# A change to a kernel

A Trainium2 kernel in raw Bass. Each change is traced through the code before it is run; then its result is given, and at the end why.

## The inputs

From the reference program:

~~~python
D_MODEL = 1024
BATCH = 1
SEQ = 2048
DEPTH = 1
SSM_WIDTH = D_MODEL // 2
SSM_GROUP = 16
SSM_GROUPS = SSM_WIDTH // SSM_GROUP
SSM_STATE = 64
SB_HEAD_DIM = 64
SB_WIDTH = D_MODEL // 2
SB_HEADS = SB_WIDTH // SB_HEAD_DIM
MIX_WIDTH = SSM_WIDTH + SB_WIDTH
IN_WIDTH = SSM_WIDTH + 3 * SB_WIDTH
Q_BLOCK = 128
MEM_LEN = 256
XA_HEADS = 4
XA_HEAD_DIM = 128
XA_WIDTH = XA_HEADS * XA_HEAD_DIM
D_FF = 4 * D_MODEL
NORM_EPS = 1e-6
DT_MIN = 1e-3
DT_MAX = 1e-1
kernel_name = "hymba_s5_stickbreaking_block"
_drawn_inputs = setup_inputs
def setup_inputs(seed: int = 0) -> dict:
    key = jax.random.key(seed)
    ks = jax.random.split(key, 32)
    def nrm(k, shape, scale):
        return jax.random.normal(k, shape, jnp.float32) * scale
    def gain(k, shape):
        return 1.0 + 0.01 * jax.random.normal(k, shape, jnp.float32)
    L = DEPTH
    n = jnp.arange(SSM_STATE, dtype=jnp.float32)
    return {
        "x": nrm(ks[0], (BATCH, SEQ, D_MODEL), 1.0),
        "mem": nrm(ks[1], (BATCH, MEM_LEN, D_MODEL), 1.0),
        "g_mix": gain(ks[2], (L, D_MODEL)),
        "w_in": nrm(ks[3], (L, D_MODEL, IN_WIDTH), D_MODEL ** -0.5),
        "ssm_a_re": -0.5 + 0.01 * jax.random.normal(ks[4], (L, SSM_GROUPS, SSM_STATE), jnp.float32),
        "ssm_a_im": jnp.pi * n + 0.01 * jax.random.normal(ks[5], (L, SSM_GROUPS, SSM_STATE), jnp.float32),
        "ssm_log_dt": jax.random.uniform(ks[6], (L, SSM_GROUPS), jnp.float32, math.log(DT_MIN), math.log(DT_MAX)),
        "ssm_b_re": nrm(ks[7], (L, SSM_GROUPS, SSM_STATE, SSM_GROUP), (2 * SSM_GROUP) ** -0.5),
        "ssm_b_im": nrm(ks[8], (L, SSM_GROUPS, SSM_STATE, SSM_GROUP), (2 * SSM_GROUP) ** -0.5),
        "ssm_c_re": nrm(ks[9], (L, SSM_GROUPS, SSM_GROUP, SSM_STATE), 0.5),
        "ssm_c_im": nrm(ks[10], (L, SSM_GROUPS, SSM_GROUP, SSM_STATE), 0.5),
        "ssm_d": nrm(ks[11], (L, SSM_WIDTH), 1.0),
        "ssm_w_glu": nrm(ks[12], (L, SSM_WIDTH, SSM_WIDTH), SSM_WIDTH ** -0.5),
        "sb_g_q": gain(ks[13], (L, SB_HEAD_DIM)),
        "sb_g_k": gain(ks[14], (L, SB_HEAD_DIM)),
        "g_out_ssm": gain(ks[15], (L, SSM_WIDTH)),
        "g_out_sb": gain(ks[16], (L, SB_WIDTH)),
        "w_out": nrm(ks[17], (L, MIX_WIDTH, D_MODEL), MIX_WIDTH ** -0.5),
        "g_xa": gain(ks[18], (L, D_MODEL)),
        "g_mem": gain(ks[19], (L, D_MODEL)),
        "xa_w_q": nrm(ks[20], (L, D_MODEL, XA_WIDTH), D_MODEL ** -0.5),
        "xa_w_kv": nrm(ks[21], (L, D_MODEL, 2 * XA_WIDTH), D_MODEL ** -0.5),
        "xa_g_q": gain(ks[22], (L, XA_HEAD_DIM)),
        "xa_g_k": gain(ks[23], (L, XA_HEAD_DIM)),
        "xa_w_o": nrm(ks[24], (L, XA_WIDTH, D_MODEL), XA_WIDTH ** -0.5),
        "g_mlp": gain(ks[25], (L, D_MODEL)),
        "w_up": nrm(ks[26], (L, D_MODEL, D_FF), D_MODEL ** -0.5),
        "w_down": nrm(ks[27], (L, D_FF, D_MODEL), D_FF ** -0.5),
    }
def setup_inputs(seed=0):
    import zlib
    import numpy as np
    out = dict(_drawn_inputs(seed))
    spreads = {}
    factors = {'g_mix': 6.438,
     'ssm_a_re': 8.0,
     'sb_g_q': 8.0,
     'sb_g_k': 8.0,
     'g_out_ssm': 8.0,
     'g_out_sb': 8.0,
     'g_xa': 8.0,
     'g_mem': 8.0,
     'xa_g_q': 8.0,
     'xa_g_k': 8.0,
     'g_mlp': 7.411}
    for name, (base, spread) in spreads.items():
        noise = np.random.default_rng([zlib.crc32(name.encode()), seed]).standard_normal(out[name].shape)
        drawn = base * np.exp(spread * noise) if base else spread * noise
        out[name] = __import__('jax').numpy.asarray(drawn.astype(out[name].dtype))
    for name, factor in factors.items():
        out[name] = (out[name] * factor).astype(out[name].dtype)
    return out
~~~

## The kernel

This version passes the check below. Parts that the changes do not touch are left out, as marked.

~~~python
import math
from contextlib import ExitStack, contextmanager
from concourse import mybir
F32 = mybir.dt.float32
F32R = mybir.dt.float32r
BF16 = mybir.dt.bfloat16
I32 = mybir.dt.int32
ALU = mybir.AluOpType
ACT = mybir.ActivationFunctionType
AX_X = mybir.AxisListType.X
P = 128
BANK = 512
D_MODEL = 1024
SEQ = 2048
SSM_WIDTH = 512
SSM_GROUP = 16
SSM_GROUPS = 32
SSM_STATE = 64
HEADS = 8
HEAD = 64
SB_WIDTH = HEADS * HEAD
MEM = 256
# ... lines 23 to 25 left out
D_FF = 4096
EPS = 1e-6
KC = D_MODEL // P
SUB = P // SSM_GROUP
CHUNKS = SEQ // SUB
DMA = 16
class Tally:
    def __init__(self, sem, per, lead=2):
        self.sem, self.per, self.lead = sem, per, lead
# ... lines 35 to 39 left out
def semaphores(nc, prefix):
    used = []
    def sem(name):
        used.append(nc.alloc_semaphore(name=prefix + name))
        return used[-1]
    yield sem
    nc.clear_and_free_semaphores(used)
    nc.all_engine_barrier()
class Chain:
    def __init__(self, eng, sem):
        self.eng, self.sem, self.base, self.n = eng, sem, 0, 0
    def begin(self, base):
# ... lines 52 to 87 left out
class ScanInputs:
    LOADS = 12
    def __init__(self, sem, small, spare, early, a_re, a_im, log_dt, b_re, b_im, c_re, c_im):
        G, PC, C = SSM_GROUPS, SSM_STATE, SSM_GROUP
        self.G, self.PC = G, PC
        self.a, self.log_dt, self.b, self.c = (a_re, a_im), log_dt, (b_re, b_im), (c_re, c_im)
        self.sem = sem
        self.params_in = sem("params_in")
        flat = spare[:, :, :].rearrange("p a f -> p (a f)")
        self.b_in = flat[:, 0:2 * G * C].rearrange("p (x g c) -> p x g c", x=2, c=C)
        self.c_rows = flat[:, 2 * G * C:2 * G * C + 12 * PC].rearrange("p (s x q) -> p s x q", s=4, x=3)
        self.a_rows = flat[0:G, 2 * G * C + 12 * PC:2 * G * C + 16 * PC].rearrange("p (x y q) -> p x y q", x=2, y=2)
        self.dt = small[:, 3 * P:3 * P + G]
        self.sgn = small[:, 3 * P + G:3 * P + G + 1]
        places = early[:, :, :].rearrange("p a f -> p (a f)")
        self.used = 0
        def home(*shape):
            size = math.prod(shape)
            place = places[:, self.used:self.used + size]
            self.used += size
            return place
        self.lam = home(2, G).rearrange("p (x g) -> p x g", g=G)
        self.num = home(16, G).rearrange("p (n g) -> p n g", g=G)
        self.abar = home(2, G).rearrange("p (x g) -> p x g", g=G)
        self.coef = home(2, G).rearrange("p (x g) -> p x g", g=G)
        self.pw = home(SUB + 1, 2, G).rearrange("p (n x g) -> p n x g", x=2, g=G)
        self.rho = home(G)
        self.turn8, self.turn64, self.turn128 = [home(2, G).rearrange("p (x g) -> p x g", g=G) for _ in range(3)]
        self.unit = home(4, G).rearrange("p (n g) -> p n g", g=G)
        later = home(2, G, C)
        self.cross = later[:, 0:2 * SUB * G].rearrange("p (n x g) -> p n x g", x=2, g=G)
        self.bb = later.rearrange("p (x g c) -> p x g c", x=2, c=C)
        self.swap = home(P)
        self.gm_raw = home(P)[0:KC, :]
# ... lines 122 to 132 left out
    def magnitude(self, dve, link):
        num, e, rho = self.num, self.num[:, 3, :], self.rho
# ... lines 135 to 139 left out
    def coefficients(self, dve, link):
        lam, num, abar, coef, sgn, e = self.lam, self.num, self.abar, self.coef, self.sgn, self.num[:, 3, :]
# ... lines 142 to 162 left out
        G, pw, cross = self.G, self.pw, self.cross
# ... lines 164 to 178 left out
        for part, src in enumerate(self.a):
# ... lines 180 to 186 left out
        for part, src in enumerate((self.c[0], self.c[1], self.c[0])):
            sp.dma_start(self.c_rows[:, :, part, :], src.rearrange("(s g) c p -> (g c) s p", s=4)).then_inc(self.params_in, DMA)
def input_projection(nc, spare, early, scan, x, g_mix, w_in, g_q, g_k, u_dram, q_dram, k_dram, v_dram):
    ROWS = 256
    STEPS = SEQ // ROWS
    with ExitStack() as ctx:
        def sb(name, shape, dt=F32):
            return ctx.enter_context(nc.sbuf_tensor("p_" + name, shape, dt))
        def ps(name, shape):
            return ctx.enter_context(nc.psum_tensor("p_" + name, shape, F32))
        sem = ctx.enter_context(semaphores(nc, "p_"))
# ... lines 198 to 261 left out
        def _(sp):
# ... lines 263 to 271 left out
            for n in range(W_PIECES):
# ... lines 273 to 278 left out
                if n == RAW - 1:
                    sp.dma_start(gq_row[:, 0, :], g_q.partition_broadcast(P)).then_inc(gains_in, DMA)
                    sp.dma_start(gq_row[:, 1, :], g_k.partition_broadcast(P)).then_inc(gains_in, DMA)
            def body(c, b, more):
# ... lines 283 to 287 left out
                def store_qk(m):
# ... lines 289 to 291 left out
                    for part, src in enumerate((q_hi, q_lo)):
                        for a in range(2):
                            sp.dma_start(dram[a, part * HEAD:(part + 1) * HEAD, :, row:row + P],
                                         src[a * HEAD:(a + 1) * HEAD, m % 2, :, :]).then_inc(qk_stored[m % 2].sem, DMA)
                def store_v(j):
                    row = c * ROWS + j * P
                    sp.wait_ge(copied.sem, copied.at(c, j + 1))
                    sp.dma_start(v_dram[row:row + P, :], v_out[:, j, :]).then_inc(v_stored[j].sem, DMA)
# ... lines 300 to 317 left out
            sp.wait_ge(scan.params_in, scan.LOADS * DMA)
# ... lines 319 to 321 left out
        def _(pool):
# ... lines 323 to 325 left out
            pool.memset(scan.sgn, 1.0).then_inc(sgn_ready, 1)
            pool.wait_ge(sgn_ready, 1)
            pool.memset(scan.sgn[0:SSM_STATE, :], -1.0).then_inc(sgn_ready, 1)
# ... lines 329 to 337 left out
        def _(act):
# ... lines 339 to 383 left out
            def body(c, b, more):
# ... lines 385 to 391 left out
                if not more:
                    act.wait_ge(angles, 1)
                    act.activation(scan.num[:, 6, :], scan.num[:, 5, :], ACT.Sin).then_inc(sines, 1)
                    act.activation(scan.num[:, 7, :], scan.num[:, 5, :], ACT.Sin, scale=0.5).then_inc(sines, 1)
# ... lines 396 to 414 left out
        def _(dve):
# ... lines 416 to 460 left out
            def body(c, b, more):
# ... lines 462 to 467 left out
                else:
                    dve.wait_ge(lam_turned, 2)
                    dve.wait_ge(scan.params_in, scan.LOADS * DMA)
                    dve.wait_ge(sgn_ready, 2)
                    link(dve.tensor_copy(scan.lam, th_ps[:, 0, 0:2 * SSM_GROUPS].rearrange("p (x g) -> p x g", x=2)))
                    scan.angle(dve, link).then_inc(angles, 1)
# ... lines 474 to 493 left out
        def _(pe):
# ... lines 495 to 517 left out
            def rows_product(c, b, n):
# ... lines 519 to 522 left out
                rows = slice(j * P, (j + 1) * P)
# ... lines 524 to 541 left out
            def body(c, b, more):
                pe.wait_ge(h_hi.sem, h_hi.at(c, 2))
                pe.wait_ge(h_lo.sem, h_lo.at(c, 2))
                if not more:
                    pe.wait_ge(scan.params_in, scan.LOADS * DMA)
                    for part in range(2):
                        pe.transpose(th_ps[:, 0, part * SSM_GROUPS:(part + 1) * SSM_GROUPS],
                                     scan.a_rows[:, part, :, :].rearrange("g a p -> g (a p)"),
                                     ident[0:SSM_GROUPS, 0:SSM_GROUPS]).then_inc(lam_turned, 1)
# ... lines 551 to 569 left out
def W_PIECE(n):
    part = (n // 4 + 1) % 4
    return 2 * (n % 4), slice(part * 512, (part + 1) * 512)
def ACC(parity, n):
    return (10 * parity + n) % 4
def attention_units():
    units = []
    for i in range(SEQ // P):
        tiles = i + 1
        parts = -(-tiles // 4)
        cuts = [tiles * n // parts * P for n in range(parts + 1)]
# ... lines 581 to 587 stand in the diff
    SCALE = HEAD ** -0.5
    WIDE = 512
    UNITS = attention_units()
    SLOTS = [(s, a, *u) for s in range(STEPS) for u in UNITS for a in range(2)]
    N = len(SLOTS)
# ... lines 593 to 595 left out
    with ExitStack() as ctx:
        def sb(name, shape, dt=F32):
            return ctx.enter_context(nc.sbuf_tensor("a_" + name, shape, dt))
        sem = ctx.enter_context(semaphores(nc, "a_"))
        q2, k2_hi, k2_lo = ahead.q2, ahead.k2_hi, ahead.k2_lo
        v = [[sb(f"v{a}{r}", [P, BLOCKS * HEAD // 2]) for r in range(3)] for a in range(2)]
# ... lines 602 to 604 left out
        yt = sb("yt", [P, 4, BANK])
# ... lines 606 to 610 left out
        z_ps = [ctx.enter_context(nc.psum_tensor(f"a_ps_z{b}", [P, WIDE], F32)) for b in range(ZS)]
        wt_ps = [ctx.enter_context(nc.psum_tensor(f"a_ps_wt{b}", [P, BANK], F32)) for b in range(2)]
        y_ps = ctx.enter_context(nc.psum_tensor("a_ps_y", [P, BANK], F32))
        ahead_loaded = sem("ahead_loaded")
        ahead_ys = sem("ahead_ys")
        constants = sem("constants")
        ones_ready = sem("ones_ready")
# ... lines 618 to 624 stand in the diff
        sig_off = sem("sig_off")
        scanned = sem("scanned")
        weighed = sem("weighed")
        turned = sem("turned")
        copied_a = sem("copied_a")
# ... lines 630 to 637 left out
        blocks_of = [s * BLOCKS + i for s, a, i, *_ in SLOTS]
        final_slot = [max(m for m in range(N) if blocks_of[m] == n) for n in range(STEPS * BLOCKS)]
        YS_AT, YS_LAG = [N - 20 + 4 * f for f in range(ahead.NF)], 2
        HIGH_AT, LOW_AT = [N, N + 2, N + 4], [N + 5, N + 6, N + 7]
        block = ctx.enter_context(nc.Block())
# ... lines 643 to 650 left out
        def load_begin(eng, a, cols, done_q, done_k):
            eng.dma_start(q2[a][:, cols].bitcast(F32), q_dram[a, :, cols]).then_inc(done_q, DMA)
            for dst, part in ((k2_hi[a][0], 0), (k2_lo[a][0], 1)):
                for copy in range(2):
                    eng.dma_start(dst[copy * HEAD:(copy + 1) * HEAD, cols].bitcast(F32),
                                  k_dram[a, part * HEAD:(part + 1) * HEAD, cols]).then_inc(done_k, DMA)
        @block.sync
        def _(sp):
            def load_half(s, half):
                cols = slice(half * HALF, (half + 1) * HALF)
                r = (2 * s + half) % 3
                if s > 0:
                    scores_of_q = final_slot[(s - 1) * BLOCKS + (BLOCKS // 2 - 1 if half == 0 else BLOCKS - 1)] + 1
                    wait(sp, scored, scores_of_q)
                for a in range(2):
                    sp.dma_start(q2[a][:, cols].bitcast(F32), q_dram[2 * s + a, :, cols]).then_inc(q_loaded[half], DMA)
                step_out = s - 1 if half else s - 2
                wait(sp, scored, (step_out + 1) * PER_STEP)
                for a in range(2):
                    for dst, part in ((k2_hi[a][r], 0), (k2_lo[a][r], 1)):
                        for copy in range(2):
                            sp.dma_start(dst[copy * HEAD:(copy + 1) * HEAD, :].bitcast(F32),
                                         k_dram[2 * s + a, part * HEAD:(part + 1) * HEAD, cols]).then_inc(k_loaded[half], DMA)
                wait_gathered(sp, (step_out + 1) * PER_STEP)
                for a in range(2):
                    h = 2 * s + a
                    sp.dma_start(v[a][r][:, :].rearrange("p (i d) -> p i d", d=HEAD),
                                 v_dram[cols, h * HEAD:(h + 1) * HEAD].rearrange("(i p) d -> p i d", p=P)).then_inc(v_loaded[half], DMA)
            def store_half(s, half):
                for part in (2 * half, 2 * half + 1):
# ... lines 681 to 687 stand in the diff
                             ).then_inc(v_loaded[0], DMA)
# ... lines 689 to 694 stand in the diff
                if s + 1 < STEPS:
                    load_half(s + 1, 0)
                    load_half(s + 1, 1)
                else:
                    sp.wait_ge(y_stored[0], STEPS * DMA)
                    ahead.load_ys(sp, yt_dram, ahead_ys)
                store_half(s, 1)
            sp.wait_ge(ahead_loaded, ahead.FIRST_LOADS * DMA)
            sp.wait_ge(ahead_ys, DMA)
        @block.gpsimd
        def _(pool):
# ... lines 706 to 712 left out
            for m, (s, a, i, k0, k1, first, last) in enumerate(SLOTS):
                at = SEQ - (i + 1) * P
                pool.wait_ge(scanned, m + 1)
                pool.wait_ge(sig_on, m + 1)
                if m >= WS:
                    pool.wait_ge(turned, first_group[m - WS + 1])
                pool.tensor_tensor(w[m % WS][:, 0:k1 - k0], on[m % ONS][:, 0:k1 - k0],
# ... lines 720 to 726 stand in the diff
                act.wait_ge(scored, m + 1)
                if m >= ONS:
                    act.wait_ge(weighed, m - ONS + 1)
                act.activation(on[m % ONS][:, 0:k1 - k0], z, ACT.Sigmoid, scale=SCALE).then_inc(sig_on, 1)
                act.activation(z, z, ACT.Sigmoid, scale=-SCALE).then_inc(sig_off, 1)
# ... lines 732 to 739 left out
            def ys_high(f):
                act.wait_ge(ahead_ys, DMA)
                act.activation(ahead.ys_hi[:, f, :], ahead.ys[:, f, :], ACT.Copy).then_inc(ahead.ys_high, 1)
            def weights_high(n):
                act.wait_ge(ahead_loaded, ahead.FIRST_LOADS * DMA)
                act.wait_ge(scored, N)
                act.activation(ahead.w_part(0, n), ahead.raw(n), ACT.Copy, scale=ahead.gain_of(n)).then_inc(ahead.w_high, 1)
# ... lines 747 to 758 left out
        def _(dve):
# ... lines 760 to 764 left out
            def scan(m):
                s, a, i, k0, k1, first, last = SLOTS[m]
# ... lines 767 to 785 left out
            def copy_y(m):
                s, a, i, k0, k1, first, last = SLOTS[m]
                if last and a == 1 and i % 2:
                    part = i // 4
                    two = slice((i % 4 - 1) * P, (i % 4 + 1) * P)
                    wait_gathered(dve, m + 1)
                    wait(dve, y_stored[part], s * DMA)
                    dve.tensor_copy(yt[:, part, two], y_ps[:, 0:2 * P]).then_inc(y_copied, 1)
            def ys_low(f):
                dve.wait_ge(ahead.ys_high, f + 1)
                dve.tensor_tensor(ahead.ys_lo[:, f, :], ahead.ys[:, f, :], ahead.ys_hi[:, f, :].bitcast(F32), ALU.subtract
                                  ).then_inc(ahead.ys_low, 1)
            def weights_low(n):
                dve.wait_ge(ahead.w_high, n + 1)
                dve.scalar_tensor_tensor(ahead.w_part(1, n), ahead.raw(n), ahead.gain_of(n), ahead.w_part(0, n).bitcast(F32),
                                         ALU.mult, ALU.subtract).then_inc(ahead.w_split, 1)
            for m in range(N + Y_LAG):
# ... lines 803 to 806 left out
                if m < N:
                    scan(m)
# ... lines 809 to 811 left out
                    weights_low(LOW_AT.index(m))
            for n in range(len(LOW_AT), ahead.W_SB):
                weights_low(n)
        @block.tensor
        def _(pe):
# ... lines 817 to 825 stand in the diff
                wait(pe, scanned, m - ZS + 1)
                c0 = k0
                while c0 < k1:
                    c1 = min(c0 + BANK - (c0 - k0) % BANK, k1, (c0 // HALF + 1) * HALF)
                    r = (2 * s + c0 // HALF) % 3
                    cols = slice(c0 % HALF, c0 % HALF + c1 - c0)
                    out = z_ps[m % ZS][:, c0 - k0:c1 - k0]
                    diagonal = first and c1 == k1
                    opens = (c0 - k0) % BANK == 0
                    closes = c1 == k1 or (c1 - k0) % BANK == 0
                    pe.matmul(out, q2[a][:, i * P:(i + 1) * P], k2_hi[a][r][:, cols], start=opens, stop=False)
                    mm = pe.matmul(out, q2[a][:, i * P:(i + 1) * P], k2_lo[a][r][:, cols], start=False, stop=closes and not diagonal)
                    if diagonal:
                        mm = pe.matmul(z_ps[m % ZS][:, k1 - P - k0:k1 - k0], ident16[:, :], never16[:, :],
                                       start=False, stop=True)
                    c0 = c1
                mm.then_inc(scored, 1)
            def turn(m):
                pe.wait_ge(weighed, m + 1)
                for g in range(first_group[m], first_group[m + 1]):
# ... lines 846 to 852 left out
            def gather(m):
                s, _, i, k0, k1, first, last = SLOTS[m]
                wait_copied(pe, first_group[m + 2] - 1)
                if first:
                    if i in (0, BLOCKS // 2):
                        pe.wait_ge(v_loaded[i // (BLOCKS // 2)], (s + 1) * 2 * DMA)
                    if i % 2 == 0:
                        wait(pe, y_copied, blocks_of[m] // 2)
                tiles = (k1 - k0) // P
                for t in range(tiles):
                    tile = k0 // P + t
                    half, row = tile // (BLOCKS // 2), tile % (BLOCKS // 2)
                    cols = slice(row * HEAD, (row + 1) * HEAD)
                    for a in range(2):
                        mm = pe.matmul(y_ps[a * HEAD:(a + 1) * HEAD, i % 2 * P:(i % 2 + 1) * P], v[a][(2 * s + half) % 3][:, cols],
# ... lines 868 to 871 left out
            for m in range(N + GATHER_LAG):
                if m + LEAD < N:
                    score(m + LEAD)
                if TURN_LAG <= m < N + TURN_LAG:
# ... lines 876 to 882 stand in the diff
    PAIRS = G // 2
    LO = 64
    US, TS, VS, SS, RS = 3, 4, 3, 3, 3
    MT = MEM // P
    H = XA_HEADS
    with ExitStack() as ctx:
        def sb(name, shape, dt=F32):
            return ctx.enter_context(nc.sbuf_tensor("s_" + name, shape, dt))
        def ps(name, shape):
            return ctx.enter_context(nc.psum_tensor("s_ps_" + name, shape, F32))
        sem = scan.sem
        ident = small[:, 2 * P:3 * P]
        swap, gm_raw = scan.swap, scan.gm_raw
        sgn, b_in, c_rows = scan.sgn, scan.b_in, scan.c_rows
# ... lines 897 to 922 stand in the diff
        o_ps = [ps("o", [P, BANK]), v_ps[2]]
        u_flat = u[:, :, :, :].rearrange("p s g n -> p (s g n)")
        mt = u_flat[:, 0:2048].rearrange("p (j f) -> p j f", j=MT)
        memt = u_flat[:, 2048:4096].rearrange("p (k m) -> p k m", k=KC)
        kt = u_flat[:, 4096:5120].rearrange("p (h m) -> p h m", h=H)
        mv = u_flat[:, 5120:6144].rearrange("p (j f) -> p j f", j=MT)
        kn = part[1][:, :, :, :, :].rearrange("p a b c n -> p (a b c n)").rearrange("p (i d) -> p i d", d=XA_HEAD)
        k_junk = part[1][:, :, :, :, :].rearrange("p a b c n -> p (a b c n)")
        k_raw = mat_in[:, :, :].rearrange("p (k a) s -> p k (a s)", k=KC)
# ... lines 932 to 960 left out
        u_in = [sem(f"u_in{i}") for i in range(US)]
# ... lines 962 to 973 left out
        within_in = sem("within_in")
# ... lines 975 to 977 left out
        v_made = sem("v_made")
        tilted_j = sem("tilted_j")
        tilted_v = sem("tilted_v")
        added = sem("added")
        scanned = sem("scanned")
        rotated = sem("rotated")
# ... lines 984 to 990 stand in the diff
            for j in range(MT):
                sp.dma_start(mt[:, j, :], mem[j * P:(j + 1) * P, :]).then_inc(mem_in, DMA)
            def load_u(slab):
                if slab >= US:
                    sp.wait_ge(y_made, 4 * (slab - US + 1))
                for l in range(SUB):
                    sp.dma_start(u[l * C:(l + 1) * C, slab % US, :, :],
                                 u_dram[slab * P:(slab + 1) * P, l, :].rearrange("(g c) n -> c g n", c=C)
                                 ).then_inc(u_in[slab % US], DMA)
            sp.dma_start(gm_raw[:, :], g_mem.rearrange("(k p) -> k p", p=P)).then_inc(gm_in, DMA)
            for n, src in enumerate((g_q, g_k)):
                sp.dma_start(gains[:, n:n + 1], src.rearrange("(p a) -> p a", a=1)).then_inc(gm_in, DMA)
            for half, (dst, done) in enumerate(((k_raw, keys_in), (v_raw, values_in))):
                for k in range(0, KC, 2):
                    sp.dma_start(dst[:, k:k + 2, :], w_kv[k * P:(k + 2) * P, half * XA_WIDTH:(half + 1) * XA_WIDTH].rearrange(
                        "(o p) f -> p o f", p=P)).then_inc(done, DMA)
# ... lines 1007 to 1011 left out
            sp.dma_start(kt_dram, kt).then_inc(kv_stored, DMA)
            sp.dma_start(mv_dram, mv).then_inc(kv_stored, DMA)
# ... lines 1014 to 1017 left out
            for l in range(SUB):
                sp.dma_start(mat_within[l * C:(l + 1) * C, :, l * C:], kern[:, :, 0:P - l * C]).then_inc(within_in, DMA)
            for p in range(PAIRS):
                if p == 4 * (4 - US):
                    load_u(US)
                sp.wait_ge(y_copied, p + 1)
                for i in range(2):
# ... lines 1025 to 1032 stand in the diff
            pool.wait_ge(consts, 2)
            for x, other in ((0, 1), (1, 0)):
                pool.tensor_tensor(swap[:, x * PC:(x + 1) * PC], ident[:, other * PC:(other + 1) * PC],
                                   sgn.to_broadcast([P, PC]), ALU.mult).then_inc(consts, 1)
            for i in range(RS):
# ... lines 1038 to 1043 left out
            def grow(p, level):
                t, m = table[p % TS], LO << level
                pool.wait_ge(part_ready[level], 4 * p + 4)
                by_s, by_c = part[level][:, :, 0, :, :], part[level][:, :, 1, :, :]
# ... lines 1048 to 1072 left out
        def _(act):
# ... lines 1074 to 1089 left out
            def copy_in(n):
# ... lines 1091 to 1093 left out
                act.activation(mat_in[:, groups, :], bank, ACT.Copy).then_inc(in_copied, 1)
# ... lines 1095 to 1116 left out
            def copy_y(p):
                act.wait_ge(y_made, p + 1)
                if p >= 2:
                    act.wait_ge(y_stored[p % 2], p // 2 * 2 * DMA)
# ... lines 1121 to 1134 left out
            for j in range(MT):
                act.wait_ge(values_made, j + 1)
                act.activation(mv[:, j, :], value_ps[j][:, :], ACT.Copy).then_inc(kv_copied, 1)
# ... lines 1138 to 1161 left out
        def _(dve):
# ... lines 1163 to 1252 left out
            def tilt(p):
                t = table[p % TS]
                dve.wait_ge(v_made, p + 1)
# ... lines 1256 to 1265 left out
            def scan(p):
                dve.wait_ge(added, p + 1)
                if p >= SS:
                    dve.wait_ge(rotated, p - SS + 1)
                    dve.wait_ge(rotated_d, p - SS + 1)
# ... lines 1271 to 1275 left out
            def rotate(p):
# ... lines 1277 to 1279 left out
                dve.tensor_tensor(s_sin[p % RS][:, :, 1:CHUNKS], table[p % TS][:, 1, :, 0:CHUNKS - 1],
                                  sigma[p % SS][:, :, 0:CHUNKS - 1], ALU.mult).then_inc(rotated_d, 1)
# ... lines 1282 to 1291 left out
        def _(pe):
# ... lines 1293 to 1333 left out
            def make_v(p):
                if p == 0:
                    pe.wait_ge(in_copied, 3 * G // 4)
                if p % 4 == 0:
                    pe.wait_ge(u_in[p // 4 % US], (p // 4 // US + 1) * SUB * DMA)
# ... lines 1339 to 1347 left out
                mm.then_inc(v_made, 1)
# ... lines 1349 to 1363 left out
            for n in range(G // 4):
                if n >= 2:
                    pe.wait_ge(kern_copied, n - 1)
                for i in range(4):
                    mm = pe.matmul(y_ps[n % 2][0:C, i * P:(i + 1) * P], bb[:, 0, 4 * n + i, :],
                                   mat_out[:, 4 * n + i, 0:SUB, :].rearrange("p l c -> p (l c)"), start=True, stop=True)
# ... lines 1370 to 1374 left out
            for n in range(G // 4):
                if n >= 2:
                    pe.wait_ge(crossed_copied, n - 1)
                mm = pe.matmul(o_ps[n % 2][:, :].rearrange("p (g l c) -> p g l c", g=4, c=C), swap[:, :],
                               mat_out[:, 4 * n:4 * n + 4, 1:SUB + 1, :], start=True, stop=True)
                mm.then_inc(crossed_made, 1)
            pe.wait_ge(kern_copied, G // 4)
            pe.wait_ge(crossed_copied, G // 4)
            for p in range(PAIRS):
                if p == 0:
                    make_v(2)
                    pe.wait_ge(within_in, SUB * DMA)
# ... lines 1387 to 1392 stand in the diff
    NF = SSM_WIDTH // P
    NCH = ROWS // SUB
    RAW = 4
    W_SB, W_GLU = 4, 2
    def __init__(self, nc, sem, small, h_raw, hv_u, y, x, u_dram, y_ssm_dram, d_skip, w_glu, g_ssm, g_sb, w_out):
        self.nc = nc
        self.y_stored = [sem(f"y_stored{part}") for part in range(SEQ // self.ROWS)]
        self.w_high, self.w_split = sem("out_high"), sem("out_split")
        self.ys_high, self.ys_low = sem("ys_high"), sem("ys_low")
        self.x, self.u_dram, self.y_ssm_dram, self.w_glu, self.w_out = x, u_dram, y_ssm_dram, w_glu, w_out
        self.u = hv_u[:, :, :].bitcast(F32).rearrange("p a (b r) -> p (a b) r", b=2)
        self.y = y[:, :, :].rearrange("p a (b r) -> p (a b) r", b=2)
        self.w_raw = h_raw[:, :self.RAW, :]
        self.xt = h_raw[:, self.RAW:self.RAW + self.TILES, :]
        self.ys = self.xt[:, self.FIRST_ROWS:, :].rearrange("p b (o r) -> p (b o) r", o=2)
        self.gain = small[:, 0:KC]
        self.skip = small[:, KC:KC + self.NF]
        self.vectors = ((g_ssm, self.gain[:, 0:self.NF]), (g_sb, self.gain[:, self.NF:KC]), (d_skip, self.skip[:, :]))
    def place(self, hv_rest, out_sb, ys_lo):
        self.q2 = [hv_rest[:, 2 * a:2 * a + 2, :].rearrange("p b f -> p (b f)") for a in range(2)]
        self.k2_hi, self.k2_lo = ([[late[:, a, :] if r == 2 else out_sb[:, 4 * r + 2 * part + a, :] for r in range(3)]
                                   for a in range(2)] for part, late in enumerate((hv_rest[:, 4:6, :], ys_lo)))
# ... lines 1415 to 1423 left out
    def load_uy(self, sp, c, which, done):
        src, dst = ((self.u_dram, self.u), (self.y_ssm_dram, self.y))[which]
        for f in range(self.NF):
            sp.dma_start(dst[:, f, :].rearrange("p (l n) -> p l n", l=SUB),
                         src[f * P:(f + 1) * P, :, c * self.NCH:(c + 1) * self.NCH]).then_inc(done, DMA)
    def load_x(self, sp, c, j, done):
        row = c * self.ROWS + j * P
        sp.dma_start(self.xt[:, j, :], self.x[row:row + P, :]).then_inc(done, DMA)
    def load_weights(self, sp, n, done):
# ... lines 1433 to 1438 left out
        sp.dma_start(self.raw(n), src).then_inc(done, DMA)
    def load_first(self, sp, done):
        self.load_uy(sp, 0, 0, done)
        self.load_uy(sp, 0, 1, done)
        for src, dst in self.vectors:
            with self.nc.allow_non_contiguous_dma(reason="512 single values"):
                sp.dma_start(dst, src.rearrange("(k p) -> p k", p=P)).then_inc(done, DMA)
# ... lines 1446 to 1449 left out
    def load_ys(self, sp, yt_dram, done):
        sp.dma_start(self.ys[:, :, :], yt_dram[:, 0:self.ROWS].rearrange("(f p) r -> p f r", p=P)).then_inc(done, DMA)
    FIRST_ROWS = 2
    FIRST_LOADS = 2 * NF + 3 + RAW + FIRST_ROWS
class CrossInputs:
# ... lines 1455 to 1457 left out
    def __init__(self, sem, small, h_raw, hv_u, x1_dram, w_q):
        self.sem, self.x1_dram, self.w_q = sem, x1_dram, w_q
        self.ident = small[:, P:2 * P]
        self.first_stat = small[:, 3 * P + 64:3 * P + 68]
        self.hv_u = hv_u
        self.ident_ready = sem("ident_ready")
        self.g_loaded = sem("g_loaded")
        self.w_hi_ready = sem("w_hi_ready")
        self.w_split = sem("w_split")
        self.first_normed = sem("first_normed")
        self.w_raw = h_raw[:, :self.RAW, :]
        self.xt = h_raw[:, self.RAW:self.RAW + self.TILES, :]
        self.w_loaded = [sem(f"w_loaded{i}") for i in range(self.RAW)]
        self.x_loaded = [sem(f"x_loaded{i}") for i in range(self.TILES)]
        self.x1_stored = sem("x1_stored")
# ... lines 1473 to 1488 left out
def mix_heads(nc, first, yt_dram, x1_dram, cross, g_xa):
    ROWS, TILES, NF, RAW = first.ROWS, first.TILES, first.NF, first.RAW
# ... lines 1491 to 1493 left out
    with ExitStack() as ctx:
        def sb(name, shape, dt=F32):
            return ctx.enter_context(nc.sbuf_tensor("m_" + name, shape, dt))
        def ps(name, shape):
            return ctx.enter_context(nc.psum_tensor("m_ps_" + name, shape, F32))
        sem = ctx.enter_context(semaphores(nc, "m_"))
# ... lines 1500 to 1558 left out
        def w_piece(n):
            m = n - W_SB
            if 0 <= m < W_GLU:
                rows = slice(2 * m, 2 * m + 2)
# ... lines 1563 to 1566 left out
        def _(sp):
# ... lines 1568 to 1570 left out
            for done in w_loaded + x_loaded[:first.FIRST_ROWS] + [ys_loaded]:
                sp.sem_inc(done, DMA)
# ... lines 1573 to 1588 left out
            for n in range(RAW, W_PIECES):
                if n == W_SB + W_GLU:
                    for part in range(STEPS):
                        sp.wait_ge(first.y_stored[part], SB_WIDTH // P * DMA)
# ... lines 1593 to 1657 left out
        def _(act):
# ... lines 1659 to 1689 left out
            def split(n):
                act.wait_ge(w_loaded[n % RAW], (n // RAW + 1) * DMA)
                hi, lo, k = w_piece(n)
                if k is None:
                    act.activation(hi, raw(n), ACT.Copy).then_inc(w_hi_ready, 1)
                else:
                    act.activation(hi, raw(n), ACT.Copy, scale=gain[:, k:k + 1]).then_inc(w_hi_ready, 1)
# ... lines 1697 to 1724 left out
        def _(dve):
# ... lines 1726 to 1747 left out
            def norms(c, half):
                sums, done = ((ys_summed, ys_normed), (y2_summed, y2_normed))[half]
# ... lines 1750 to 1753 left out
                dve.tensor_copy(norm[:, half, :], stat[:, 2, half, :]).then_inc(done.sem, 1)
            LINKS = 2 * (1 + RSQRT_LINKS)
            def split(n):
                dve.wait_ge(w_hi_ready, n + 1)
                hi, lo, k = w_piece(n)
                if k is None:
                    dve.tensor_tensor(lo, raw(n), hi.bitcast(F32), ALU.subtract).then_inc(w_split, 1)
# ... lines 1761 to 1830 left out
        def _(pe):
# ... lines 1832 to 1847 left out
            def sums(c, half, squares):
                folds, done, read = ((ys_folded, ys_summed, y2_normed), (y2_folded, y2_summed, ys_normed))[half]
# ... lines 1850 to 1867 left out
            def rows(j):
# ... lines 1869 to 1890 left out
class UpInputs:
    ROWS = 1024
    FB = 256
    SLOTS = 4
    READY = 8
    ONE, TWO, SIX, SEVEN, FOUR, FIVE, THREE = range(7)
    def __init__(self, nc, ctx, small, h_raw, hv_first, w_raw, x2_dram, x2_sums, g_mlp, w_up):
        def sb(name, shape, dt=F32):
            return ctx.enter_context(nc.sbuf_tensor("h_" + name, shape, dt))
        KH = KC // 2
        self.nc = nc
        self.sem = ctx.enter_context(semaphores(nc, "f_"))
        self.last_stored = self.sem("last_stored")
        self.x2_dram, self.x2_sums, self.g_mlp, self.w_up = x2_dram, x2_sums, g_mlp, w_up
        self.h_raw = h_raw
        self.xr = sb("xr", [P, 4, 1024])
        self.w_raw = w_raw
        self.w_sum = sb("w_sum", [P, 3, KH, P])
        self.wv_all = sb("wv", [P, 7, 1024], F32R)
        self.hv_first = hv_first
        self.ident = small[:, P:2 * P]
        self.g_col = small[:, 32:32 + KC]
        self.stat = small[:, 64:128].rearrange("p (i n) -> p i n", n=SEQ // P)
        self.raw = self.w_raw[:, :, :].rearrange("p a (b f) -> p (a b) f", f=self.FB)
        self.A11, self.A12 = self.raw[:, :KH, :P], self.raw[:, KH:, :P]
        self.A21, self.A22 = self.raw[:, :KH, P:], self.raw[:, KH:, P:]
        self.S1, self.S2, self.S3 = (self.w_sum[:, i, :, :] for i in range(3))
        self.S4 = self.S2
        self.H11, self.H12 = self.h_raw[:, :KH, :BANK], self.h_raw[:, :KH, BANK:]
        self.H21, self.H22 = self.h_raw[:, KH:, :BANK], self.h_raw[:, KH:, BANK:]
        self.W_SRC = {self.ONE: self.A11, self.SIX: self.S2, self.TWO: self.A12, self.SEVEN: self.S3,
                      self.FIVE: self.S1, self.FOUR: self.A22, self.THREE: self.S4}
        self.W_SUMS = {self.FIVE: 1, self.SIX: 2, self.SEVEN: 3, self.THREE: 4}
# ... lines 1924 to 1945 left out
    def copy(self, dve, n, src):
        cols = slice(n % 8 * P, (n % 8 + 1) * P)
        return dve.tensor_tensor(self.h_raw[:, :, cols], src, self.g_col[:, :, None].to_broadcast([P, KC, P]), ALU.mult)
def cross_attention(nc, cross, x1_dram, kt_dram, mv_dram, w_q, w_o, x2_dram, x2_sums, up):
    TILES = cross.TILES
    STEPS = SEQ // (P * TILES)
    H = XA_HEADS
    SCALE = XA_HEAD ** -0.5
    MT = MEM // P
    RAW = cross.RAW
    TRAIL = 2
    with ExitStack() as ctx:
        def sb(name, shape, dt=F32):
            return ctx.enter_context(nc.sbuf_tensor("x_" + name, shape, dt))
        def ps(name, shape):
            return ctx.enter_context(nc.psum_tensor("x_ps_" + name, shape, F32))
        sem = cross.sem
# ... lines 1963 to 1967 left out
        kt = sb("kt", [P, H, MEM])
# ... lines 1969 to 1985 left out
        to_ps = ps("to", [P, H, P])
# ... lines 1987 to 2031 left out
        def pipeline(eng, stage, lags, before, link=None, ahead={}):
# ... lines 2033 to 2131 left out
        def _(act):
            for t in (x_squared, h_high, q_squared, o_high, exped, pt_ready, x2_squared):
                t.start(act)
            def split(n):
                act.wait_ge(w_loaded[n % RAW], (n // RAW + 1) * DMA)
                src, hi, lo = w_piece(n)
# ... lines 2138 to 2230 left out
        def _(dve):
# ... lines 2232 to 2234 left out
            def split(n):
                dve.wait_ge(w_hi_ready, n + 1)
                src, hi, lo = w_piece(n)
# ... lines 2238 to 2434 left out
def mlp(nc, up, x2_dram, w_down, a_dram, out):
    ROWS = up.ROWS
    CHUNKS2 = SEQ // ROWS
    TILES = ROWS // P
    FB = up.FB
    BLOCKS = D_FF // FB
# ... lines 2441 to 2451 left out
    with ExitStack() as ctx:
        def sb(name, shape, dt=F32):
            return ctx.enter_context(nc.sbuf_tensor("f_" + name, shape, dt))
        def ps(name, shape):
            return ctx.enter_context(nc.psum_tensor("f_ps_" + name, shape, F32))
        sem = up.sem
# ... lines 2458 to 2535 left out
        for c, first in enumerate(BOUNDS[1:], 1):
# ... lines 2537 to 2541 left out
        def _(sp):
# ... lines 2543 to 2548 left out
            def store_a(b, chunk, which, i, ff, half):
                sp.wait_ge(squared.sem, squared.at(b, which))
                f = (b - chunk * BLOCKS) * FB + ff * P
                rows = chunk * ROWS + half * BANK
                sp.dma_start(a_dram[f:f + P, rows:rows + BANK], r_tile(i)).then_inc(stored[i].sem, DMA)
            def load_a(b):
                i, t = divmod(b - ALL, DOWN_BLOCKS)
                if b == DOWN[0]:
                    for s in stored:
                        sp.wait_ge(s.sem, s.at(BLOCKS - 1, DMA))
# ... lines 2559 to 2567 left out
            def copy_x2(n):
                rows = slice(n * P, (n + 1) * P)
                sp.dma_start(out[rows, :], x2_dram[rows, :]).then_inc(x2_copied, DMA)
# ... lines 2571 to 2738 left out
        def _(dve):
# ... lines 2740 to 2745 left out
            def copy_h(n):
                dve.wait_ge(h_turned, n + 1)
                up.copy(dve, n, th_ps[n % 2][:, :, :]).then_inc(h_copied, 1)
# ... lines 2749 to 2916 left out
def decoder_block(nc, t, out):
    def scratch(name, *shape):
        return nc.dram_tensor(name, shape, F32).ap()
    u = scratch("u", SSM_WIDTH, SUB, CHUNKS)
# ... lines 2921 to 2923 left out
    y_ssm = scratch("y_ssm", SSM_WIDTH, SUB, CHUNKS)
    y_sb = scratch("y_sb", SB_WIDTH, SEQ)
    x1 = scratch("x1", SEQ, D_MODEL)
    x2 = scratch("x2", SEQ, D_MODEL)
    x2_sums = scratch("x2_sums", P, SEQ // P)
# ... lines 2929 to 2952 stand in the diff
                mix_heads(nc, first, y_sb, x1, cross, t["g_xa"])
                out_ctx.close()
                hv_first = [hv_u[:, :, :]] + [hv_rest[:, i:i + 2, :] for i in (4, 0, 2)]
                up = UpInputs(nc, ctx, small, h_raw, hv_first, w_raw, x2, x2_sums, t["g_mlp"], t["w_up"])
                cross_attention(nc, cross, x1, kt, mv, t["xa_w_q"], t["xa_w_o"], x2, x2_sums, up)
                row_ctx.close()
                cross_ctx.close()
                mlp(nc, up, x2, t["w_down"], a, out)
INPUTS = ("x", "mem", "g_mix", "w_in", "ssm_a_re", "ssm_a_im", "ssm_log_dt", "ssm_b_re", "ssm_b_im", "ssm_c_re",
          "ssm_c_im", "ssm_d", "ssm_w_glu", "sb_g_q", "sb_g_k", "g_out_ssm", "g_out_sb", "w_out", "g_xa", "g_mem",
          "xa_w_q", "xa_w_kv", "xa_g_q", "xa_g_k", "xa_w_o", "g_mlp", "w_up", "w_down")
# ... lines 2964 to 2977 left out
~~~

## The check

Each version is built for the chip and then run in the instruction-level simulator with its race detector on. The run must end, and the outputs must be finite and agree with the reference within bounds. A version can fail by a data race, a semaphore race, a deadlock, NaN or inf, wrong values, a read of memory that it has not written, or a refusal by the build. The simulator fills memory that was never written with NaN and refuses most reads of bytes that still belong to an earlier tile.

## Change 1, to the kernel above

~~~diff
--- before.py
+++ after.py
@@ -581,7 +581,7 @@
         for n in range(parts - 1, -1, -1):
             units.append((i, cuts[n], cuts[n + 1], n == parts - 1, n == 0))
     return units
-def stick_breaking(nc, q_dram, k_dram, v_dram, yt_dram, ahead):
+def stick_breaking(nc, begin, q_dram, k_dram, v_dram, yt_dram, ahead):
     BLOCKS = SEQ // P
     HALF = SEQ // 2
     STEPS = HEADS // 2
@@ -618,7 +618,6 @@
         q_loaded = [sem(f"q_loaded{h}") for h in range(2)]
         k_loaded = [sem(f"k_loaded{h}") for h in range(2)]
         v_loaded = [sem(f"v_loaded{h}") for h in range(2)]
-        begin_loaded = [sem(f"begin_loaded{a}") for a in range(2)]
         y_stored = ahead.y_stored
         scored = sem("scored")
         sig_on = sem("sig_on")
@@ -681,7 +680,6 @@
                     wait(sp, y_copied, (s * BLOCKS + (part + 1) * 4) // 2)
                     sp.dma_start(yt_dram[s * P:(s + 1) * P, part * BANK:(part + 1) * BANK], yt[:, part, :]
                                  ).then_inc(y_stored[part], DMA)
-            load_begin(sp, 0, slice(0, BANK), begin_loaded[0], begin_loaded[0])
             for a in range(2):
                 sp.dma_start(v[a][0][:, :].rearrange("p (i d) -> p i d", d=HEAD),
                              v_dram[0:HALF, a * HEAD:(a + 1) * HEAD].rearrange("(i p) d -> p i d", p=P)
@@ -689,6 +687,8 @@
             for a in range(2):
                 load_begin(sp, a, slice(BANK, HALF), q_loaded[0], k_loaded[0])
             load_half(0, 1)
+            for done in begin.y_ssm_stored:
+                sp.wait_ge(done, SSM_GROUPS // 2 * DMA)
             ahead.load_first(sp, ahead_loaded)
             for s in range(STEPS):
                 store_half(s, 0)
@@ -720,7 +720,6 @@
                                    left[a][i % 2][:, at + k0 + 1:at + k1 + 1], ALU.mult).then_inc(weighed, 1)
         @block.scalar
         def _(act):
-            load_begin(act, 1, slice(0, BANK), begin_loaded[1], begin_loaded[1])
             def sigmoids(m):
                 s, a, i, k0, k1, first, last = SLOTS[m]
                 z = z_ps[m % ZS][:, 0:k1 - k0]
@@ -817,9 +816,7 @@
             pe.wait_ge(constants, 5)
             def score(m):
                 s, a, i, k0, k1, first, last = SLOTS[m]
-                if s == 0 and i == 0:
-                    pe.wait_ge(begin_loaded[a], 5 * DMA)
-                elif i == (BANK // P if s == 0 else 0) or i == BLOCKS // 2 and first:
+                if i == (BANK // P if s == 0 else 0) or i == BLOCKS // 2 and first:
                     half = i // (BLOCKS // 2)
                     pe.wait_ge(q_loaded[half], (s + 1) * 2 * DMA)
                     pe.wait_ge(k_loaded[half], (s + 1) * 8 * DMA)
@@ -876,7 +873,7 @@
                     turn(m - TURN_LAG)
                 if m > GATHER_LAG and (m - GATHER_LAG) % 2:
                     gather(m - GATHER_LAG - 1)
-def ssm_scan(nc, small, scan, u_dram, y_dram, mem, g_mem, w_kv, g_q, g_k, kt_dram, mv_dram):
+def ssm_scan(nc, small, scan, begin, u_dram, y_dram, mem, g_mem, w_kv, g_q, g_k, kt_dram, mv_dram):
     PC = SSM_STATE
     G = SSM_GROUPS
     C = SSM_GROUP
@@ -897,26 +894,27 @@
         num, coef, pw, rho, unit, bb = scan.num, scan.coef, scan.pw, scan.rho, scan.unit, scan.bb
         turn8, turn64, turn128 = scan.turn8, scan.turn64, scan.turn128
         cc = sb("cc", [P, 2, G * C])
+        u = sb("u", [P, US, 8, CHUNKS])
+        mat_in = sb("mat_in", [P, G, P])
+        sigma = [sb(f"sigma{i}", [P, 2, CHUNKS]) for i in range(SS)]
+        y0 = sb("y0", [P, 2, CHUNKS])
         wide = sb("wide", [P, G * P])
         scratch = wide[:, 0:2 * G * C].rearrange("p (i f) -> p i f", i=2)
         kern = wide[0:C, :].rearrange("p (g s) -> p g s", g=G)
         low = sb("low", [P, 2, G, LO])
-        mat_in = sb("mat_in", [P, G, P])
         mat_in_j = sb("mat_in_j", [P, G, P])
         mat_out = sb("mat_out", [P, G, SUB + 1, C])
         mat_out_j = sb("mat_out_j", [P, G, SUB * C])
         t_in = mat_out_j[:, :, :].rearrange("p g (l c) -> p g l c", c=C)
         mat_within = sb("mat_within", [P, G, P])
-        u = sb("u", [P, US, 8, CHUNKS])
         tables = sb("tables", [P, TS, 4 * CHUNKS])
         table = [tables[:, i, :].rearrange("p (a g n) -> p a g n", a=2, g=2) for i in range(TS)]
         grid = tables[:, :, :].rearrange("p i f -> p (i f)")
         part = [sb(f"part{level}", [P, 2, 2, 2, LO << level]) for level in range(2)]
         tilted = [b_in[:, i, :, :].rearrange("p (a g) c -> p a (g c)", a=2) for i in range(2)]
-        sigma = [sb(f"sigma{i}", [P, 2, CHUNKS]) for i in range(SS)]
         s_cos = [sb(f"s_cos{i}", [P, 2, CHUNKS]) for i in range(RS)]
         s_sin = [sb(f"s_sin{i}", [P, 2, CHUNKS]) for i in range(RS)]
-        y = [sb("y0", [P, 2, CHUNKS]), num.rearrange("p n g -> p (n g)").rearrange("p (i n) -> p i n", i=2)]
+        y = [y0, num.rearrange("p n g -> p (n g)").rearrange("p (i n) -> p i n", i=2)]
         v_ps = [ps(f"v{i}", [P, BANK]) for i in range(VS)]
         j_ps = [ps(f"j{i}", [P, BANK]) for i in range(2)]
         y_ps = [ps(f"y{i}", [P, BANK]) for i in range(2)]
@@ -984,7 +982,8 @@
         rotated_d = sem("rotated_d")
         y_made = sem("y_made")
         y_copied = sem("y_copied")
-        y_stored = [sem(f"y_stored{i}") for i in range(2)]
+        y_stored = begin.y_ssm_stored
+        begin_in = sem("begin_in")
         block = ctx.enter_context(nc.Block())
         @block.sync
         def _(sp):
@@ -1025,8 +1024,14 @@
                     g = 2 * p + i
                     sp.dma_start(y_dram[g * C:(g + 1) * C, :, :].rearrange("c l n -> l c n"), y[p % 2][:, i, :]
                                  ).then_inc(y_stored[p % 2], DMA)
-            for b in range(2):
-                sp.wait_ge(y_stored[b], PAIRS * DMA)
+                if p == 0:
+                    sp.wait_ge(within_in, SUB * DMA)
+                if p < 8:
+                    begin.load_k(sp, p % 2, p // 2 % 2, p // 4, begin_in)
+                elif p in (12, 13):
+                    sp.wait_ge(v_made, 10)
+                    begin.load_q(sp, p - 12, begin_in)
+            sp.wait_ge(begin_in, begin.LOADS * DMA)
         @block.gpsimd
         def _(pool):
             fill_identity(pool, ident[:, :], consts)
@@ -1387,6 +1392,18 @@
                 elif p + 2 < PAIRS:
                     make_v(p + 2)
                 make_y(p)
+class ScoreBegin:
+    LOADS = 10
+    def __init__(self, nc, sem, q_dram, k_dram, home_q, home_k):
+        self.q_dram, self.k_dram = q_dram, k_dram
+        self.y_ssm_stored = [sem(f"y_ssm_stored{i}") for i in range(2)]
+        self.q2 = nc.alloc_sbuf_tensor_at("begin_q", [P, 4, 1024], F32R, offset=home_q)
+        self.k2 = nc.alloc_sbuf_tensor_at("begin_k", [P, 4, 1024], F32R, offset=home_k)
+    def load_q(self, sp, a, done):
+        sp.dma_start(self.q2[:, 2 * a, 0:BANK].bitcast(F32), self.q_dram[a, :, 0:BANK]).then_inc(done, DMA)
+    def load_k(self, sp, copy, part, a, done):
+        sp.dma_start(self.k2[copy * HEAD:(copy + 1) * HEAD, 2 * part + a, 0:BANK].bitcast(F32),
+                     self.k_dram[a, part * HEAD:(part + 1) * HEAD, 0:BANK]).then_inc(done, DMA)
 class MixInputs:
     ROWS = 512
     TILES = ROWS // P
@@ -2929,24 +2946,26 @@
     a = scratch("a", D_FF, SEQ)
     kt = scratch("kt", P, XA_HEADS, MEM)
     mv = scratch("mv", P, MEM // P, XA_WIDTH)
-    with nc.sbuf_tensor("small", [P, 480], F32) as small:
+    with nc.sbuf_tensor("small", [P, 480], F32) as small, ExitStack() as cross_ctx:
+        sem = cross_ctx.enter_context(semaphores(nc, "x_"))
+        home_q = nc.sbuf_base + 12 * 1024 * 4
+        begin = ScoreBegin(nc, sem, q, k, home_q, home_q + 6 * 1024 * 4)
         with nc.sbuf_tensor("spare", [P, 2, 1024], F32) as spare, nc.sbuf_tensor("early", [P, 3, 1024], F32) as early, \
-                semaphores(nc, "s_") as sem:
-            scan = ScanInputs(sem, small, spare, early, t["ssm_a_re"], t["ssm_a_im"], t["ssm_log_dt"], t["ssm_b_re"], t["ssm_b_im"],
+                semaphores(nc, "s_") as scan_sem:
+            scan = ScanInputs(scan_sem, small, spare, early, t["ssm_a_re"], t["ssm_a_im"], t["ssm_log_dt"], t["ssm_b_re"], t["ssm_b_im"],
                               t["ssm_c_re"], t["ssm_c_im"])
             input_projection(nc, spare, early, scan, t["x"], t["g_mix"], t["w_in"], t["sb_g_q"], t["sb_g_k"], u, q, k, v)
-            ssm_scan(nc, small, scan, u, y_ssm, t["mem"], t["g_mem"], t["xa_w_kv"], t["xa_g_q"], t["xa_g_k"], kt, mv)
+            ssm_scan(nc, small, scan, begin, u, y_ssm, t["mem"], t["g_mem"], t["xa_w_kv"], t["xa_g_q"], t["xa_g_k"], kt, mv)
         with nc.sbuf_tensor("h_raw", [P, KC, 1024], F32) as h_raw, nc.sbuf_tensor("hv_u", [P, 2, 1024], F32R) as hv_u, \
                 nc.sbuf_tensor("w_raw", [P, 2, 1024], F32) as w_raw, nc.sbuf_tensor("hv_rest", [P, 6, 1024], F32R) as hv_rest, \
-                ExitStack() as cross_ctx, ExitStack() as out_ctx:
+                ExitStack() as out_ctx:
             out_sb = out_ctx.enter_context(nc.sbuf_tensor("out_sb", [P, 8, 1024], F32R))
             ys_lo = out_ctx.enter_context(nc.sbuf_tensor("ys_lo", [P, 2, 1024], F32R))
-            sem = cross_ctx.enter_context(semaphores(nc, "x_"))
             cross = CrossInputs(sem, small, h_raw, hv_u, x1, t["xa_w_q"])
             first = MixInputs(nc, sem, small, h_raw, hv_u, w_raw, t["x"], u, y_ssm, t["ssm_d"], t["ssm_w_glu"], t["g_out_ssm"],
                               t["g_out_sb"], t["w_out"])
             first.place(hv_rest, out_sb, ys_lo)
-            stick_breaking(nc, q, k, v, y_sb, first)
+            stick_breaking(nc, begin, q, k, v, y_sb, first)
             with ExitStack() as ctx, ExitStack() as row_ctx:
                 g_row = row_ctx.enter_context(nc.sbuf_tensor("g_row", [P, D_MODEL], F32, side="right"))
                 cross.place(hv_rest, g_row)
~~~

### Trace

Step 1. Hunks in order.
- `stick_breaking` takes `begin`.
- The two `begin_loaded` semaphores go.
- SP's `load_begin(sp, 0, slice(0, BANK), ...)` goes.
- SP waits on both `begin.y_ssm_stored` before `ahead.load_first`.
- ACT's `load_begin` for a=1 goes.
- `score` loses its begin wait.
- `ssm_scan` takes `begin`.
- `u`, `mat_in`, `sigma`, `y0` are allocated before `wide`.
- `y_stored` becomes `begin.y_ssm_stored`, and `begin_in` is new.
- The SP loop gains loads of k and q. Its closing wait moves from `y_stored` to `begin_in`.
- `ScoreBegin` is new, with two tensors at fixed offsets.
- In `decoder_block`, `x_` semaphores open earlier, and the scan's are renamed `scan_sem`.

Step 2. Do the fixed offsets meet the later tensors? In units of 1024 floats after `small`: `h_raw` 0-8, `hv_u` 8-10, `w_raw` 10-12, `hv_rest` 12-18, `out_sb` 18-26, `ys_lo` 26-28. `home_q` is 12 units and `home_k` is 18. `place` gives q2[a] as `hv_rest[:, 2 * a:2 * a + 2, :]`, and `load_q` writes `self.q2[:, 2 * a, 0:BANK]`, the first 512 columns of q2[a]. For r=0, k2 is `out_sb[:, 2 * part + a, :]`, and `load_k` writes `self.k2[..., 2 * part + a, 0:BANK]`. The bytes agree, and the sources match those in `load_begin`.

Step 3. What lies there during the scan? `spare` 0-2, `early` 2-5, `cc` (2*512 floats) 5-6, `u` with US=3 (3*8*256 = 6144) 6-12, `mat_in` (32*128 = 4096) 12-16, three `sigma` of 512 floats 16-17.5, `y0` 17.5-18, `wide` (4096) 18-22. So `begin_q` covers exactly `mat_in`, and `begin_k` covers `wide`. The unit sizes are multiples of 128 bytes, so no padding should shift them. The reorder leaves the total unchanged.

Step 4. Can `load_k` overwrite live data in `wide`? `kern` is `wide[0:C]`, last read by the eight `mat_within` DMAs, which raise `within_in`. At p=0 SP executes `sp.wait_ge(within_in, SUB * DMA)`, 128, the full count, before the first `load_k`. By the Trainium skill's DMA page, the full count means that the data has landed, so the sources were read too. `scratch` is another view of `wide`, on all partitions. Its users are in left-out DVE lines. Its name and place put it in coefficient work, ahead of `kern` being copied into the same bytes. SP has also passed `y_copied` 1, which follows scan(0) on DVE and PE's make_y(0). No printed use comes after that.

Step 5. Can `load_q` overwrite live parts of `mat_in`? For a=0 it covers floats 0-511, groups 0-3, pairs 0-1. For a=1 it covers floats 2048-2559, groups 16-19, pairs 8-9. Before each, `sp.wait_ge(v_made, 10)` requires pairs 0 to 9, since make_v runs in pair order with one increment per pair on its last matmul. The body of make_v is left out; pair p is taken to read groups 2p and 2p+1. PE completes matmuls in program order by the tensor-engine page of the Trainium skill, so ten increments mean that the reads of pair 9 are over. The `k_raw` view of `mat_in` serves the memory keys, before `copy_in` fills `mat_in`.

Step 6. Are all begin loads issued? p=0..7 gives copy p%2, part p//2%2, a p//4: (0,0,0), (1,0,0), (0,1,0), (1,1,0), then the same with a=1. All eight k pieces appear once. p=12 and p=13 give q for a=0 and a=1. Ten loads of 16 make 160, and SP ends with `sp.wait_ge(begin_in, begin.LOADS * DMA)`, 160. The semaphore is freed with the `s_` set only after that.

Step 7. May SP hang in the new waits? `within_in` rests on DMAs already issued by SP. At p=12 SP has already passed `y_copied` >= 13, and y of pair 12 needs v of pair 12, so `v_made` >= 10 already holds. `load_u(US)` at p=4 stays in its place. No cycle.

Step 8. The y stores are now in flight when the scan ends. Who may write their sources? `y[0]` is at 17.5-18, inside `hv_rest[:, 5]`, which is k2_hi[1][2]. `y[1]` is `num`, in `early`, near the start of unit 2, inside `h_raw`. Slot r=2 is first loaded by `load_half(1, 0)`, after `load_first`. Before that SP runs `load_begin` with columns 512-1023 (units 12, 14, 18-21) and `load_half(0, 1)`: q columns in units 13 and 15, k with r=1 in units 22-25. Tensors made by `stick_breaking` start at 28. None touches 17.5-18 or unit 2. `ahead.load_first` writes `h_raw`, but after the new waits.

Step 9. Is the waited count right? Each `y_stored[b]` gets 8 pairs times 2 stores times 16, which is 256; `SSM_GROUPS // 2 * DMA` is 256. Equal, and every increment is needed. The same wait orders the `y_ssm` DRAM stores ahead of `load_uy(sp, 0, 1, done)`. Later readers, in `mix_heads`, come after that phase. ACT's wait of `p // 2 * 2 * DMA` in copy_y counts only stores already issued, because the next store into that buffer needs the copy itself.

Step 10. Lifetime of that semaphore: it comes from the `x_` set, opened outside the scan, so clearing `s_` leaves it alone. `cross_ctx.close()` clears it after cross attention; the outer exit then finds an empty stack. `CrossInputs` and `MixInputs` still receive `sem`, the `x_` one, and `ssm_scan` uses `scan.sem`.

Step 11. Does PE read complete data without the begin wait? For s=0, units with i<4 have at most four tiles, k1 <= 512, and query columns below 512: all within the begin loads. SP's 160-wait and the barrier in `semaphores` precede the next phase on PE. At i=4 the condition `i == (BANK // P if s == 0 else 0)` fires: `q_loaded[0]` 32 from two loads, `k_loaded[0]` 128 from eight. Both are reached by the two remaining `load_begin` calls. At s=1 the counts 64 and 256 follow as before.

Step 12. Operand legality: `begin_q` and `begin_k` are F32R, bitcast to F32 for DMA as in `load_begin`, so there is no cast on SP. How the builder treats `alloc_sbuf_tensor_at` overlapping stacked tensors is not printed, nor is the meaning of `nc.sbuf_base` beyond its name. Reads go through `hv_rest` and `out_sb`, whose bytes at those addresses have been written.

Step 13. Weighing. No count or address disagrees. The riskiest access is `load_q` into `mat_in` while PE still makes v for later pairs; `sp.wait_ge(v_made, 10)` closes it, since pairs 8 and 9 own the bytes overwritten last. `load_k` over `wide` is closed by the `within_in` wait. What remains is an unseen late use of `scratch` or a builder objection to overlapping allocations. The forecast is a pass.

Verdict before the run: it passes the check (chance of passing: 83 in 100).

### Result

The version read memory that it had not written, or went out of bounds.

~~~text
RuntimeError: Attempt to read data for sbuf tensor hv_rest (id: 55) accessed memory that's potentially conflicting with
  - begin_q_49 (line 1400, 
~~~

## Trying a fix

The message, cut after `(line 1400, `, concerns a read through `hv_rest` (id 55); 49 and line 1400 belong to `begin_q`, made by `alloc_sbuf_tensor_at`. Change 1's `load_q` writes units 12 and 14 as `begin_q`. `score` still reads those bytes as `q2[a]`, a view of `hv_rest`, from the first unit on. Written bytes are not enough: they still belong to the earlier tensor. `load_k` plants the same slip for `begin_k` against `out_sb`.

A repair must read each byte through its last writer. For q, blocks 0-3 of step 0 suffice. For k, the unit of i=4 spans columns 256 to 640 in one matmul, mixing owners at 512. So `load_begin` must also write its keys through `begin.k2`, and step 0 must read all first-half keys there.

~~~diff
--- before.py
+++ after.py
@@ -650,5 +650,5 @@
         def load_begin(eng, a, cols, done_q, done_k):
             eng.dma_start(q2[a][:, cols].bitcast(F32), q_dram[a, :, cols]).then_inc(done_q, DMA)
-            for dst, part in ((k2_hi[a][0], 0), (k2_lo[a][0], 1)):
+            for dst, part in ((begin.k2[:, a, :], 0), (begin.k2[:, 2 + a, :], 1)):
                 for copy in range(2):
                     eng.dma_start(dst[copy * HEAD:(copy + 1) * HEAD, cols].bitcast(F32),
@@ -831,6 +831,10 @@
                     opens = (c0 - k0) % BANK == 0
                     closes = c1 == k1 or (c1 - k0) % BANK == 0
-                    pe.matmul(out, q2[a][:, i * P:(i + 1) * P], k2_hi[a][r][:, cols], start=opens, stop=False)
-                    mm = pe.matmul(out, q2[a][:, i * P:(i + 1) * P], k2_lo[a][r][:, cols], start=False, stop=closes and not diagonal)
+                    query = (begin.q2[:, 2 * a, :] if s == 0 and i < BANK // P else q2[a])[:, i * P:(i + 1) * P]
+                    early = s == 0 and c0 < HALF
+                    key_hi = begin.k2[:, a, :] if early else k2_hi[a][r]
+                    key_lo = begin.k2[:, 2 + a, :] if early else k2_lo[a][r]
+                    pe.matmul(out, query, key_hi[:, cols], start=opens, stop=False)
+                    mm = pe.matmul(out, query, key_lo[:, cols], start=False, stop=closes and not diagonal)
                     if diagonal:
                         mm = pe.matmul(z_ps[m % ZS][:, k1 - P - k0:k1 - k0], ident16[:, :], never16[:, :],
~~~

Every step 0 query block and key chunk now has one owner, the tensor it is read through. Chunks never cross `HALF`, and `load_half(1, 1)` rewrites all of slot r=0 through `out_sb` before its next reads. Addresses, counts and space stay the same. What remains is a fault hidden behind this first read, such as the y stores left in flight past the scan, or a left-out reader of `q2` or `k2_hi`. A pass is likely. Chance of passing: 83 in 100.

The patched version passed the check.

The run confirms that reading each byte through its last writer satisfies the ownership check; the patched version was not run on a chip. The patch only quiets the check: every matmul reads the same addresses, and no wait, count or overlap is given up. "`load_begin` must also write its keys through `begin.k2`" is too strong: by the code, cutting `c1` at `BANK` in step 0 would also separate the owners.

## Why change 1 failed

The rule is the check's: the simulator "refuses most reads of bytes that still belong to an earlier tile", whatever the address. Before the change `load_begin` wrote step 0's first columns through `q2[a]`, `k2_hi[a][0]` and `k2_lo[a][0]`, the views that `score` read. By this layout a chip, which sees only addresses, would have read the loaded values; likely only the checker objects (not run on a chip).

The trace in hindsight. Step 12 went wrong. It saw the exact place, "Reads go through `hv_rest` and `out_sb`, whose bytes at those addresses have been written", and closed it on addresses alone, although the check's own sentence on earlier tiles was printed. Steps 2 and 11 rest on the same assumption, "The bytes agree" and "all within the begin loads": both are right about addresses, and neither asks which name wrote the bytes.

Step 13 named `load_q` into `mat_in` as the riskiest access; the read in `score`, left unchanged while its load moved, was riskier. The sums in steps 3, 6 and 9 hold on recount: 10 loads make 160, and 16 stores per buffer make 256.

To carry over. When a load is moved ahead into a tensor placed by hand at another tensor's future address, check that every consumer reads each byte through the tensor that it was last written through; matching addresses do not satisfy a checker that tracks ownership by tensor.
